# A change to a kernel

A Trainium2 kernel in raw Bass. Each change is traced through the code before it is run; then its result is given, and at the end why.

## The inputs

From the reference program:

~~~python
D_MODEL = 1024
BATCH = 1
SEQ = 512
DEPTH = 1
CHUNK = 64
SSD_HEADS = 8
SSD_HEAD_DIM = 64
SSD_WIDTH = SSD_HEADS * SSD_HEAD_DIM
SSD_GROUPS = 2
SSD_STATE = 128
CONV_WIDTH = 4
XBC_WIDTH = SSD_WIDTH + 2 * SSD_GROUPS * SSD_STATE
HGRN_HEADS = 4
HGRN_HEAD_DIM = 128
HGRN_WIDTH = HGRN_HEADS * HGRN_HEAD_DIM
HGRN_BLOCK = 32
MIX_WIDTH = SSD_WIDTH + HGRN_WIDTH
IN_WIDTH = SSD_WIDTH + XBC_WIDTH + SSD_HEADS + 4 * HGRN_WIDTH
N_EXPERT_GROUPS = 4
EXPERTS_PER_GROUP = 4
N_EXPERTS = N_EXPERT_GROUPS * EXPERTS_PER_GROUP
TOP_K = 2
EXPERT_DIM = 256
EPS = 1e-6
kernel_name = "hymba_ssd_hgrn2_hmoe_trunk"
_drawn_inputs = setup_inputs
def setup_inputs(seed: int = 0) -> dict:
    key = jax.random.key(seed)
    ks = jax.random.split(key, 24)
    f32 = jnp.float32
    nrm = lambda k, shp, sc: jax.random.normal(k, shp, f32) * sc
    dt0 = jnp.exp(jax.random.uniform(ks[5], (DEPTH, SSD_HEADS), f32, math.log(1e-3), math.log(1e-1)))
    return {
        "x": nrm(ks[0], (BATCH, SEQ, D_MODEL), 1.0),
        "norm_mix_w": 1.0 + nrm(ks[1], (DEPTH, D_MODEL), 0.02),
        "w_in": nrm(ks[2], (DEPTH, D_MODEL, IN_WIDTH), D_MODEL ** -0.5),
        "conv_w": nrm(ks[3], (DEPTH, CONV_WIDTH, XBC_WIDTH), CONV_WIDTH ** -0.5),
        "conv_b": nrm(ks[4], (DEPTH, XBC_WIDTH), 0.02),
        "dt_bias": dt0 + jnp.log(-jnp.expm1(-dt0)),
        "a_log": jnp.log(jax.random.uniform(ks[6], (DEPTH, SSD_HEADS), f32, 1.0, 16.0)),
        "d_skip": 1.0 + nrm(ks[7], (DEPTH, SSD_HEADS), 0.1),
        "ssd_norm_w": 1.0 + nrm(ks[8], (DEPTH, SSD_WIDTH), 0.02),
        "hgrn_lb_logits": nrm(ks[9], (DEPTH, HGRN_WIDTH), 0.1),
        "hgrn_norm_w": 1.0 + nrm(ks[10], (DEPTH, HGRN_WIDTH), 0.02),
        "w_out": nrm(ks[11], (DEPTH, MIX_WIDTH, D_MODEL), MIX_WIDTH ** -0.5),
        "norm_ffn_w": 1.0 + nrm(ks[12], (DEPTH, D_MODEL), 0.02),
        "router_group": nrm(ks[13], (DEPTH, D_MODEL, N_EXPERT_GROUPS), D_MODEL ** -0.5),
        "router_expert": nrm(ks[14], (DEPTH, D_MODEL, N_EXPERTS), D_MODEL ** -0.5),
        "w_gate": nrm(ks[15], (DEPTH, N_EXPERTS, D_MODEL, EXPERT_DIM), D_MODEL ** -0.5),
        "w_up": nrm(ks[16], (DEPTH, N_EXPERTS, D_MODEL, EXPERT_DIM), D_MODEL ** -0.5),
        "w_down": nrm(ks[17], (DEPTH, N_EXPERTS, EXPERT_DIM, D_MODEL), EXPERT_DIM ** -0.5),
        "final_norm_w": 1.0 + nrm(ks[18], (D_MODEL,), 0.02),
    }
def setup_inputs(seed=0):
    import zlib
    import numpy as np
    out = dict(_drawn_inputs(seed))
    spreads = {}
    factors = {'ssd_norm_w': 3.103, 'hgrn_norm_w': 3.097, 'norm_ffn_w': 2.897, 'final_norm_w': 2.906}
    for name, (base, spread) in spreads.items():
        noise = np.random.default_rng([zlib.crc32(name.encode()), seed]).standard_normal(out[name].shape)
        drawn = base * np.exp(spread * noise) if base else spread * noise
        out[name] = __import__('jax').numpy.asarray(drawn.astype(out[name].dtype))
    for name, factor in factors.items():
        out[name] = (out[name] * factor).astype(out[name].dtype)
    return out
~~~

## The kernel

This version passes the check below. Parts that the changes do not touch are left out, as marked.

~~~python
from contextlib import ExitStack
import concourse.bass as bass
from concourse import mybir
ALU = mybir.AluOpType
ACT = mybir.ActivationFunctionType
AX_X = mybir.AxisListType.X
F32 = mybir.dt.float32
F32R = mybir.dt.float32r
BF16 = mybir.dt.bfloat16
F16 = mybir.dt.float16
I32 = mybir.dt.int32
U32 = mybir.dt.uint32
P = 128
UNIT = 2048
EPS = 1e-6
BLK = 32
# ... lines 17 to 21 left out
        self.eng, self.sem, self.n = eng, sem, 0
# ... lines 23 to 26 left out
    def link(self, ins):
        self.mark(ins)
        self.eng.wait_ge(self.sem, self.n)
    def sync(self, n=None):
        self.eng.wait_ge(self.sem, self.n if n is None else n)
def trunk(nc, x, norm_mix_w, w_units, w_dt, conv_w, conv_b, dt_bias, a_log, d_skip, ssd_norm_w, hgrn_lb_logits,
          hgrn_norm_w, norm_ffn_w, w_cols, w_router, w_gate_up, w_down, final_norm_w, out):
    _, T, D = x.shape
    TT = T // P
    KD = D // P
    CONV = conv_w.shape[1]
    SH = dt_bias.shape[1]
# ... lines 39 to 43 left out
    GS = 2
    HPG = SH // GS
    GW = SW // GS
    MT = (SW + HW) // P
    NE = w_gate_up.shape[0]
    G = w_router.shape[1] // KD - NE
    EG = NE // G
    FE = w_gate_up.shape[3] // KD
    assert T == 512 and D == 1024 and XBC == SW + 2 * GS * P and HPG * P == 512 and FE == 256
    UC = UNIT // KD
# ... lines 54 to 61 left out
    n_in = len(units)
    units += [("o", j * UC) for j in range(D // UC)]
    n_front = len(units)
    groups = []
    unit_end = []
# ... lines 67 to 69 left out
    def evacuated(g):
        who = groups[g][1]
        return who, sum(w == who for _, w in groups[:g + 1])
    n_in_groups = unit_end[n_in - 1]
    halves_out = [(n_in, 0), (n_in + 1, 0), (n_in, 1), (n_in + 1, 1)]
# ... lines 75 to 81 stand in the diff
        unit_no.setdefault(kind, []).append(n)
    xgroup = [sum(groups[i][0] == "x" for i in range(g)) for g in range(len(groups))]
    U = unit_no
# ... lines 85 to 99 left out
    RAW = 3
    SPL = 2
# ... lines 102 to 104 left out
    NL = G + NE
    YB = 4
    with ExitStack() as ctx:
        def sb(name, shape, dt=F32):
            return ctx.enter_context(nc.sbuf_tensor(name, shape, dt))
        def sem(name):
            return ctx.enter_context(nc.semaphore(name))
        raw = sb("raw", [P, RAW, UNIT])
        wh = sb("wh", [P, SPL, UNIT], F32R)
        wl = sb("wl", [P, SPL, UNIT], F32R)
        acth = sb("acth", [P, KD * T], F32R)
        actl = sb("actl", [P, KD * T], F32R)
        bc = sb("bc", [P, D])
        Xf = sb("X", [P, HGB * HROW])
        X = Xf[:, 0:TT * D].rearrange("p (t n) -> p t n", t=TT)
        arena = sb("arena", [P, 22528])
        ident = sb("ident", [P, P])
        identb = sb("identb", [P, P], BF16)
        ones = sb("ones", [P, P])
        upto = sb("upto", [P, P])
        negm = sb("negm", [P, P], BF16)
        blockm = sb("blockm", [P, P])
        rows = sb("rows", [P, P])
        cols = sb("cols", [P, 44])
        hc = sb("hc", [P, 40])
# ... lines 130 to 137 stand in the diff
        hidh = sb("hidh", [P, FE], F32R)
        hidl = sb("hidl", [P, FE], F32R)
        eps = sb("eps", [P, 2])
        gate = sb("gate", [P, 2, 2 * UC])
        rt = sb("rt", [P, KD, G + NE])
        reset = sb("reset", [P, 2, T], BF16)
        rth = sb("rth", [P, KD, 2 * NL], F32R)
        turn2 = sb("turn2", [P, 2, UC], F32R)
# ... lines 146 to 150 left out
        W = HH * P
# ... lines 152 to 162 left out
        b32, b128, ep, en, x32, x64, ke = (part(W) for _ in range(7))
        qb = part(2 * W).rearrange("p (b n) -> p b n", b=2)
        sct = part(2 * W).rearrange("p (b n) -> p b n", b=2)
        ket = part(W)
        S = part(W)
        sq = part(W)
        hs, yt = S, x32
        assert ofs[0] <= 22528
        gsq = arena[:, hg0:hg0 + 4 * W]
# ... lines 172 to 177 stand in the diff
        ofs[0] = 0
# ... lines 179 to 213 left out
        before = part(P // 2).bitcast(BF16)
# ... lines 215 to 219 left out
        early = [raw[:, 1, 0:D], raw[:, 1, D:2 * D], arena[:, 0:D], arena[:, D:2 * D]]
# ... lines 221 to 223 left out
        def down_high(e):
# ... lines 225 to 230 stand in the diff
        x_in = [sem(f"x_in{i}") for i in range(TT)]
        bc_in = sem("bc_in")
        const_in = sem("const_in")
        dtw_in = sem("dtw_in")
        raw_in = [sem(f"raw_in{i}") for i in range(RAW)]
        xres_in = sem("xres_in")
        out_st = sem("out_st")
        pool_step = sem("pool_step")
# ... lines 239 to 244 stand in the diff
        ah_ok = sem("ah_ok")
        al_ok = sem("al_ok")
        cols_t = sem("cols_t")
        hc_ok = sem("hc_ok")
        wh_ok = sem("wh_ok")
        wl_ok = sem("wl_ok")
        wlp_ok = sem("wlp_ok")
        grp = sem("grp")
        ev_act = sem("ev_act")
        ev_dve = sem("ev_dve")
        sgm_ok = sem("sgm_ok")
        dtw_h = sem("dtw_h")
        dtw_l = sem("dtw_l")
        dt_f = sem("dt_f")
        dt_c = sem("dt_c")
# ... lines 260 to 263 left out
        cum_mm = sem("cum_mm")
# ... lines 265 to 271 left out
        hg_sb = sem("hg_sb")
# ... lines 273 to 280 left out
        cv_t = sem("cv_t")
# ... lines 282 to 288 stand in the diff
        ss_h = sem("ss_h")
# ... lines 290 to 340 left out
        hid_tr = sem("hid_tr")
        hh_ok = sem("hh_ok")
        hl_ok = sem("hl_ok")
# ... lines 344 to 350 left out
        fin_ok = sem("fin_ok")
# ... lines 352 to 358 stand in the diff
        six_mm = sem("six_mm")
        six_ok = sem("six_ok")
        h2_dram = nc.dram_tensor("h2_dram", (T, HROW), F32, kind="Internal").ap()
        pairs_dram = nc.dram_tensor("pairs_dram", (2 * T, D), F32, kind="Internal").ap()
# ... lines 363 to 380 left out
        def wait_a(eng, r, blocks, half=0):
            eng.wait_ge(wla_ok, r * (2 * NE - 1) + 2 * blocks + half - (blocks >= 2))
        def front_src(u):
            kind, c = units[u]
            return w_units[((co if kind == "o" else 0) + c) // UC]
        def split_by(eng, u):
            if u in pool_units:
                eng.wait_ge(wlp_ok, pool_units.index(u) + 1)
            else:
                eng.wait_ge(wl_ok, u + 1 - sum(n < u for n in pool_units))
        block = ctx.enter_context(nc.Block())
        @block.sync
# ... lines 393 to 402 stand in the diff
                (rows[32:40, :], conv_b[0].rearrange("(f p) -> f p", p=P)),
# ... lines 404 to 407 left out
            ):
# ... lines 409 to 415 stand in the diff
                    sp.dma_start(bc[:, SW:SW + HW], hgrn_norm_w[0:1, :].broadcast_to([P, HW])).then_inc(mixw_in, 16)
                if u >= RAW:
                    split_by(sp, u - RAW)
                sp.dma_start(raw[:, u % RAW, :], front_src(u)).then_inc(raw_in[u % RAW], 16)
# ... lines 420 to 422 left out
            sp.dma_start(bc[:, :], norm_ffn_w[0:1, :].broadcast_to([P, D])).then_inc(bc2_in, 16)
# ... lines 424 to 452 left out
            def load_early(rows_done, first_round=False):
                for j in range(YB):
                    sp.wait_ge(sca_out[j], rows_done)
                if first_round:
# ... lines 457 to 463 stand in the diff
            load_c(0)
# ... lines 465 to 482 left out
            for tt in range(TT):
                sp.dma_start(late[tt], pairs_dram[T + tt * P:T + (tt + 1) * P, :]).then_inc(late_in[tt], 16)
# ... lines 485 to 489 left out
        def _(pool):
            ch = Chain(pool, pool_step)
# ... lines 492 to 500 stand in the diff
            ch.link(gp.memset(blockm[:, :], 1.0))
            for m in (ident, identb):
                gp.affine_select(out=m[:, :], in_=m[:, :], compare_op=ALU.not_equal, fill=1.0, base=0,
                                 pattern=[[-1, P]], channel_multiplier=1)
            gp.affine_select(out=upto[:, :], in_=upto[:, :], compare_op=ALU.is_ge, fill=0.0, base=0,
# ... lines 506 to 511 stand in the diff
            gp.affine_select(out=bm, in_=bm, compare_op=ALU.is_ge, fill=0.0, base=0,
                             pattern=[[-BLK, P // BLK], [0, BLK]], channel_multiplier=1)
            gp.memset(reset[:, 0, :].rearrange("p (n c) -> p n c", c=BLK)[:, :, 0:1], 0.0)
# ... lines 515 to 521 stand in the diff
                                 ALU.subtract).then_inc(wlp_ok, 1)
            def weigh_gate(n, j):
                pool.wait_ge(ev_dve, evacuated(unit_end[U["g"][n]] - 2 + j)[1])
                c, t2 = slice(n * UC, (n + 1) * UC), slice(2 * j, 2 * j + 2)
# ... lines 526 to 532 stand in the diff
# ... lines 533 to 612 left out
        def _(act):
# ... lines 614 to 616 left out
            def round_unit(u):
                act.wait_ge(raw_in[u % RAW], 16 * (u // RAW + 1))
                if u >= SPL:
                    act.wait_ge(grp, unit_end[u - SPL])
                sc.activation(wh[:, u % SPL, :], raw[:, u % RAW, :], ACT.Copy).then_inc(wh_ok, 1)
            def root(dst, sums, scale, e=0):
                return sc.activation(dst, sums, ACT.Sqrt, scale=scale, bias=eps[:, e:e + 1])
            def round_turned(done, tt, banks=None):
                for i in (2 * tt, 2 * tt + 1):
                    act.wait_ge(tr_ok, done + i + 1)
                    half = i % 2
# ... lines 628 to 647 stand in the diff
            for what, n in order:
# ... lines 649 to 728 left out
                elif what == "hg_out":
# ... lines 730 to 733 left out
                    sc.activation(sq, bank[5][:, :], ACT.Square).then_inc(hg_sq, 1)
                elif what == "conv_t":
# ... lines 736 to 738 left out
# ... lines 739 to 746 stand in the diff
# ... lines 747 to 752 left out
                elif what == "roots":
                    act.wait_ge(hg_ev, TT)
# ... lines 755 to 763 stand in the diff
            def squares(s):
                u, tp = halves_out[s]
                act.wait_ge(ev_dve, evacuated(n_in_groups + s)[1])
# ... lines 767 to 828 left out
            sc.activation(r1[:, 4], r1[:, 5], ACT.Exp).then_inc(e2_ok, 1)
            ch.link(sc.activation(dec[:, 0, 0:1], ident[:, 0:1], ACT.Silu))
            def round_tokens(step, b):
                for h in range(2):
                    act.wait_ge(g_tr, step * 2 + (h + 1))
                    sc.activation(gth[b][:, h * 512:(h + 1) * 512], bank[2 + h][:, :], ACT.Copy).then_inc(gh_ok, 1)
            def silu(step, e):
# ... lines 836 to 841 stand in the diff
                    round_c(r, base, e)
# ... lines 843 to 850 stand in the diff
                elif e + 1 < NE:
                    round_c(r, base, e + 1)
                if e + 1 < NE:
# ... lines 854 to 859 stand in the diff
                act.wait_ge(dn, step * 2 + 4)
                sc.activation(ysb[e % YB][:, 512:1024], bank[6][:, :], ACT.Copy).then_inc(y1_ok, 1)
# ... lines 862 to 886 left out
        def _(dve):
            ve = nc.vector
            ch = Chain(dve, dve_step)
            def rest_turned(done, tt, banks=None):
                for i in (2 * tt, 2 * tt + 1):
                    dve.wait_ge(ah_ok, done + i + 1)
                    half = i % 2
                    src = bank[i if banks is None else banks[half]]
                    ks = slice(4 * half, 4 * half + 4)
                    dst = actl[:, :].rearrange("p (k t) -> p k t", k=KD)[:, ks, tt * P:(tt + 1) * P]
                    hi = acth[:, :].rearrange("p (k t) -> p k t", k=KD)[:, ks, tt * P:(tt + 1) * P].bitcast(F32)
                    ve.tensor_tensor(dst, src[:, :].rearrange("p (k t) -> p k t", k=4), hi,
                                     ALU.subtract).then_inc(al_ok, 1)
# ... lines 900 to 908 left out
            def ssd_normed(tt):
                for gr in range(GS):
                    c = slice(gr * GW, (gr + 1) * GW)
                    ins = ve.scalar_tensor_tensor(X[:, tt, c], X[:, tt, c],
# ... lines 913 to 930 stand in the diff
                if what == "unit":
# ... lines 932 to 974 left out
                elif what == "keys":
                    dve.wait_ge(sgm_ok, 1)
                    for hd in range(HH):
                        ins = ve.tensor_scalar(kk[:, :, hd * P:(hd + 1) * P], kk[:, :, hd * P:(hd + 1) * P],
                                               lb[:, 2, hd:hd + 1], lb[:, 1, hd:hd + 1], ALU.mult, ALU.add)
# ... lines 980 to 988 stand in the diff
# ... lines 989 to 1016 left out
# ... lines 1017 to 1024 stand in the diff
# ... lines 1025 to 1043 left out
                elif what == "hg_operands":
# ... lines 1045 to 1058 left out
                    ve.tensor_tensor(qb[:, i % 2, :], qb[:, i % 2, :], q[:, i, :], ALU.mult).then_inc(hg_ops, 1)
                elif what == "hg_scores":
                    i = n
                    dve.wait_ge(hg_sc, i + 1)
# ... lines 1063 to 1070 stand in the diff
                    ve.tensor_copy(X[:, i, SW:SW + HW], bank[5][:, :]).then_inc(hg_ev, 1)
                    if i + 1 < TT:
                        dve.wait_ge(hg_kv, i + 1)
                        for hd in range(HH):
                            c = slice(hd * P, (hd + 1) * P)
                            ins = ve.scalar_tensor_tensor(S[:, c], S[:, c], dec[:, i % 2, hd:hd + 1], bank[6][:, c],
                                                          ALU.mult, ALU.add)
# ... lines 1078 to 1083 stand in the diff
                        ch.link(ve.memset(hs, 0.0))
                    else:
# ... lines 1086 to 1097 stand in the diff
                    ve.tensor_tensor(xw.rearrange("p (h c) -> p h c", h=SH), xdt.rearrange("p (h c) -> p h c", h=SH),
                                     sm[:, 14, i * SH:(i + 1) * SH].unsqueeze(2).broadcast_to([P, SH, SP]), ALU.mult)
                    dve.wait_ge(ss_exp, i + 1)
# ... lines 1101 to 1289 left out
            def dve_expert(r, base, e, first_round):
                step, b = base + e, e % 2
                if 0 < e < NE - 1:
# ... lines 1293 to 1299 stand in the diff
                    split_c(step + 1, e + 1, 0)
# ... lines 1301 to 1306 left out
            def dve_round(r, base, first_round=False):
# ... lines 1308 to 1325 left out
                ve.tensor_tensor(wl[:, 0, c], raw_a[1][:, c], wh[:, 0, c].bitcast(F32), ALU.subtract).then_inc(wl1_ok, 1)
# ... lines 1327 to 1331 left out
                for e in range(NE):
# ... lines 1333 to 1340 stand in the diff
                dve.wait_ge(ge_ok, 1)
# ... lines 1342 to 1373 left out
        def _(pe):
            te = nc.tensor
            ak = acth[:, :].rearrange("p (k t) -> p k t", k=KD)
            al = actl[:, :].rearrange("p (k t) -> p k t", k=KD)
# ... lines 1378 to 1392 stand in the diff
                    ins = te.matmul(acc_ap, a, b, start=(j == 0), stop=(j == n - 1))
                return ins
# ... lines 1395 to 1401 left out
            def unit(u, g, parts=(0, 1)):
# ... lines 1403 to 1406 left out
                for j in parts:
# ... lines 1408 to 1426 left out
                    ins.then_inc(grp, 1)
                    g += 1
# ... lines 1429 to 1459 stand in the diff
                    if i >= 1:
# ... lines 1461 to 1466 left out
                    for hd in range(HH):
# ... lines 1468 to 1475 left out
                        ins = te.transpose(bank[2][:, c], ke[:, c], ident[:, :])
# ... lines 1477 to 1484 stand in the diff
# ... lines 1485 to 1500 left out
                elif what == "conv_t":
# ... lines 1502 to 1512 left out
                    for tt in range(TT):
                        ins = te.transpose(bank[b][:, tt * P:(tt + 1) * P], src[:, tt * P:(tt + 1) * P], ident[:, :])
# ... lines 1515 to 1520 stand in the diff
# ... lines 1521 to 1524 left out
# ... lines 1525 to 1535 stand in the diff
                                        stop=True)
                    ins.then_inc(ss_mm, 1)
# ... lines 1538 to 1667 left out
            def gate_up_a(r, step, e, b):
                pe.wait_ge(gl_ok, step * 2 + 3)
                pe.wait_ge(hid_ok, step)
                wait_a(pe, r, e, 1)
                gate_up(b, 0, (0, 1), True, False)
                if e == 1:
                    pe.wait_ge(wl1_ok, r + 1)
                else:
                    wait_a(pe, r, e + 1)
                gate_up(b, 0, (2, 3), False, False).then_inc(gu_a, 1)
            def gate_up_b(step, b):
# ... lines 1679 to 1693 stand in the diff
                    gate_up_b(step + 1, 1 - b)
                pe.wait_ge(hl_ok, step + 2)
                pe.wait_ge(wlc_ok, step * 2 + 2)
                c3h = down_high(e).rearrange("p (k n) -> p k n", k=2)
                c3l = down_low(e).rearrange("p (k n) -> p k n", k=2)
                for h in range(2):
                    pe.wait_ge(y0_ok if h == 0 else y1_ok, step + 1)
# ... lines 1701 to 1708 stand in the diff
# ... lines 1709 to 1754 left out
~~~

## The check

Each version is built for the chip and then run in the instruction-level simulator with its race detector on. The run must end, and the outputs must be finite and agree with the reference within bounds. A version can fail by a data race, a semaphore race, a deadlock, NaN or inf, wrong values, a read of memory that it has not written, or a refusal by the build. The simulator fills memory that was never written with NaN and refuses most reads of bytes that still belong to an earlier tile. The race detector takes semaphore waits and drains, with what follows from them, as order. Queue order serves between TensorE's matmuls and transposes, except in the row-tile case below; on another engine it does not order a compute instruction's write after an earlier compute instruction's read, whatever the distance. It also counts as data races, when nothing orders them, two engines on one PSUM bank and 32-partition quadrant, reads included; two matmuls from different row tiles of one tiling mode into one bank and quadrant; and two Pool instructions in which different Q7 cores both read or both write the same 16 partitions, the cores being counted from each operand's start partition. A wait on an engine's compute instruction covers its earlier compute instructions. Most reads of SBUF or PSUM bytes last written under another tensor's name are refused, padding included.

## Change 1, to the kernel above

~~~diff
--- before.py
+++ after.py
@@ -75,7 +75,7 @@
     halves_out += [(u, tp) for u in range(n_in + 2, n_front) for tp in range(2)]
     for u in range(n_in, n_front):
         unit_end[u] = n_in_groups + halves_out.index((u, 1)) + 1
-    pool_units = (0, 1, n_in + 1)
+    pool_units = (0, 1, 11, n_in + 1)
     turn_banks = ((3, 4), (2, 7), (3, 4), (6, 7))
     unit_no = {}
     for n, (kind, _) in enumerate(units):
@@ -130,8 +130,9 @@
         lb = sb("lb", [P, 4, HH])
         bc8 = sb("bc8", [P, 3, SH])
         dtw = sb("dtw", [P, KD * SH])
-        dtwh = sb("dtwh", [P, KD * SH], F32R)
-        dtwl = sb("dtwl", [P, KD * SH], F32R)
+        dtw3 = dtw[:, :].rearrange("p (k n) -> p k n", k=KD)
+        dtwb = sb("dtwb", [P, KD, 2, SH], F32R)
+        fold = sb("fold", [P, SH])
         sm = sb("sm", [P, 16, TT * SH])
         st = sb("st", [P, 6, 24])
         dec = sb("dec", [P, 2, HH])
@@ -172,6 +173,13 @@
         E = arena[:, conv0:conv0 + SH * P]
         xdt = arena[:, conv0 + 1024:conv0 + 1536]
         xw = arena[:, conv0 + 1536:conv0 + 2048]
+        NC = TT * SH
+        pieces = dtw[0:3 * NC, 0:P // 2].bitcast(BF16)
+        taken = rows[0:3 * NC, 0:P // 2].bitcast(BF16)
+        own = rows[0:3 * NC, P // 2:P // 2 + NC]
+        ownb = rows[0:3 * NC, P // 2 + NC:P // 2 + NC + NC // 2].bitcast(BF16)
+        left = ket[0:3 * NC, 0:P]
+        segw = [a.bitcast(BF16)[0:3 * NC, :] for a in (x64, ke, sct[:, 0, :], qb[:, 0, :])]
         sg = q
         sz = X[:, :, 0:SW]
         xres = arena[:, TT * D:2 * TT * D].rearrange("p (t n) -> p t n", t=TT)
@@ -225,6 +233,10 @@
             return wh[:, 0, :] if e == NE - 1 else wch
         def down_low(e):
             return wl[:, 0, :] if e == NE - 1 else wcl
+        def hidden_high(e):
+            return turn2[:, 0, :] if e == NE - 1 else hidh[:, :]
+        def hidden_low(e):
+            return turn2[:, 1, :] if e == NE - 1 else hidl[:, :]
         gth = [acth[:, UNIT + b * D:UNIT + (b + 1) * D] for b in range(2)]
         gtl = [actl[:, UNIT + b * D:UNIT + (b + 1) * D] for b in range(2)]
         bank = [ctx.enter_context(nc.psum_tensor(f"bank{i}", [P, 512], F32)) for i in range(8)]
@@ -239,6 +251,8 @@
         dve_step = sem("dve_step")
         act_step = sem("act_step")
         const_ok = sem("const_ok")
+        ones_ok = sem("ones_ok")
+        bcm_ok = sem("bcm_ok")
         std_ok = sem("std_ok")
         h_ok = sem("h_ok")
         tr_ok = sem("tr_ok")
@@ -282,7 +296,6 @@
         cv_ev = sem("cv_ev")
         gt_th = sem("gt_th")
         ss_mm = sem("ss_mm")
-        ss_seg = sem("ss_seg")
         ss_exp = sem("ss_exp")
         ss_m = sem("ss_m")
         ss_y = sem("ss_y")
@@ -352,7 +365,8 @@
         ra_in, rb_in, rc_in = ([sem(f"{n}{b}") for b in range(WSETS)] for n in ("ra_in", "rb_in", "rc_in"))
         gat_in = [sem(f"gat_in{j}") for j in range(HGB)]
         sca_out = [sem(f"sca_out{j}") for j in range(YB)]
-        early_in = [sem(f"early_in{t}") for t in range(TT)]
+        early_in = sem("early_in")
+        segw_ok = sem("segw_ok")
         late_in = [sem(f"late_in{t}") for t in range(TT)]
         early_ok = sem("early_ok")
         six_v = sem("six_v")
@@ -393,10 +407,9 @@
         def _(sp):
             for tt in range(TT):
                 sp.dma_start(X[:, tt, :], x[0, tt * P:(tt + 1) * P, :]).then_inc(x_in[tt], 16)
-                if tt == 1:
-                    sp.dma_start(bc[:, :], norm_mix_w[0:1, :].broadcast_to([P, D])).then_inc(bc_in, 16)
             sp.dma_start(dtw[:, :], w_dt).then_inc(dtw_in, 16)
-            sp.dma_start(raw[:, 0, :], front_src(0)).then_inc(raw_in[0], 16)
+            for u in range(2):
+                sp.dma_start(raw[:, u, :], front_src(u)).then_inc(raw_in[u], 16)
             n = 0
             for dst, src in (
                 (rows[0:32, :], conv_w[0].rearrange("k (f p) -> (k f) p", p=P)),
@@ -409,7 +422,7 @@
                 sp.dma_start(dst, src).then_inc(const_in, 16)
                 n += 1
             assert n == CONSTS
-            for u in range(1, n_front):
+            for u in range(2, n_front):
                 if u == RAW:
                     sp.wait_ge(h_ok, TT)
                     sp.dma_start(bc[:, 0:SW], ssd_norm_w[0:1, :].broadcast_to([P, SW])).then_inc(mixw_in, 16)
@@ -457,7 +470,7 @@
                     wait_a(sp, 0, NE - 2)
                     sp.wait_ge(wlb_ok, (NE - 2) * 2)
                 for tt in range(TT):
-                    sp.dma_start(early[tt], pairs_dram[tt * P:(tt + 1) * P, :]).then_inc(early_in[tt], 16)
+                    sp.dma_start(early[tt], pairs_dram[tt * P:(tt + 1) * P, :]).then_inc(early_in, 16)
             def sp_later(r, base):
                 sp_round(r, base)
                 load_early(r * (16 * PER_Y) + 16 * PER_Y)
@@ -492,9 +505,10 @@
             gp = nc.gpsimd
             gp.memset(eps[:, 0:1], EPS)
             gp.memset(eps[:, 1:2], 4 * EPS).then_inc(eps_ok, 1)
+            gp.memset(ones[:, :], 1.0).then_inc(ones_ok, 1)
             gp.memset(ident[:, :], 0.0)
+            gp.memset(fold[:, :], 0.0)
             gp.memset(identb[:, :], 0.0)
-            gp.memset(ones[:, :], 1.0)
             gp.memset(upto[:, :], 1.0)
             gp.memset(negm[:, :], 0.0)
             gp.memset(reset[:, :, :], 1.0)
@@ -506,6 +520,9 @@
                              pattern=[[1, P]], channel_multiplier=-1)
             gp.affine_select(out=negm[:, :], in_=negm[:, :], compare_op=ALU.is_ge, fill=NEG, base=0,
                              pattern=[[1, P]], channel_multiplier=-1)
+            for first_row in (0, SH):
+                ch.link(gp.affine_select(out=fold[:, :], in_=fold[:, :], compare_op=ALU.not_equal, fill=1.0,
+                                         base=-first_row, pattern=[[-1, SH]], channel_multiplier=1))
             ch.link(gp.affine_select(out=blockm[:, :], in_=blockm[:, :], compare_op=ALU.is_ge, fill=0.0, base=0,
                                      pattern=[[1, P]], channel_multiplier=-1))
             bm = blockm[:, :].rearrange("p (n c) -> p n c", c=BLK)
@@ -515,7 +532,7 @@
             gp.memset(sct[:, :, :], 0.0)
             gp.memset(reset[:, 1, :].rearrange("p (n c) -> p n c", c=P)[:, :, 0:1], 0.0).then_inc(const_ok, 1)
             pool.wait_ge(dtw_h, 1)
-            gp.tensor_tensor(dtwl[:, :], dtw[:, :], dtwh[:, :].bitcast(F32), ALU.subtract).then_inc(dtw_l, 1)
+            gp.tensor_tensor(dtwb[:, :, 1, :], dtw3, dtwb[:, :, 0, :].bitcast(F32), ALU.subtract).then_inc(dtw_l, 1)
             def split_unit(u):
                 pool.wait_ge(wh_ok, u + 1)
                 gp.tensor_tensor(wl[:, u % SPL, :], raw[:, u % RAW, :], wh[:, u % SPL, :].bitcast(F32),
@@ -526,7 +543,7 @@
                 gp.tensor_tensor(sg[:, t2, c], sg[:, t2, c],
                                  bc[:, SW + n * UC:SW + (n + 1) * UC].unsqueeze(1).broadcast_to([P, 2, UC]),
                                  ALU.mult).then_inc(gw_ok, 1)
-            for u in range(SPL):
+            for u in (*range(SPL), U["z"][1]):
                 split_unit(u)
             pool.wait_ge(mixw_in, 32)
             weigh_gate(0, 0)
@@ -628,20 +645,24 @@
                     src = bank[i if banks is None else banks[half]]
                     dst = acth[:, :].rearrange("p (k t) -> p k t", k=KD)[:, 4 * half:4 * half + 4, tt * P:(tt + 1) * P]
                     sc.activation(dst, src[:, :].rearrange("p (k t) -> p k t", k=4), ACT.Copy).then_inc(ah_ok, 1)
+            act.dma_start(gate[0:1, :, :].rearrange("p a b -> p (a b)"), norm_mix_w[0:1, :]).then_inc(bc_in, 16)
             act.wait_ge(eps_ok, 1)
             root(hidh[:, 0:1], eps[:, 0:1], 1.0)
-            for tt in range(TT):
+            def mean_square(tt):
                 act.wait_ge(x_in[tt], 16)
                 ch.link(sc.activation(arena[:, tt * D:(tt + 1) * D], X[:, tt, :], ACT.Square,
                                       accum_out=st[:, 0, tt:tt + 1]))
                 root(st[:, 2, tt:tt + 1], st[:, 0, tt:tt + 1], 1.0 / D).then_inc(std_ok, 1)
-                if tt >= 2:
-                    round_turned(0, tt - 2)
-            act.wait_ge(dtw_in, 16)
-            sc.activation(dtwh[:, :], dtw[:, :], ACT.Copy).then_inc(dtw_h, 1)
+            for tt in range(TT):
+                mean_square(tt)
+                if tt == TT - 2:
+                    act.wait_ge(dtw_in, 16)
+                    sc.activation(dtwb[:, :, 0, :], dtw3, ACT.Copy).then_inc(dtw_h, 1)
+            round_turned(0, 0)
+            round_turned(0, 1)
+            round_unit(0)
             round_turned(0, TT - 2)
             round_turned(0, TT - 1)
-            round_unit(0)
             round_unit(1)
             g = gates = 0
             used_gate = []
@@ -739,8 +760,12 @@
                     dst = xs[:, :, j * P:(j + 1) * P] if j < 4 else btok[:, :, (j - 4) * P:(j - 3) * P]
                     sc.activation(dst, src, ACT.Copy).then_inc(cv_ev, 1)
                 elif what == "ssd_scores":
-                    act.wait_ge(ss_seg, n + 1)
-                    sc.activation(E, E, ACT.Exp).then_inc(ss_exp, 1)
+                    act.wait_ge(ss_mm, n + 1)
+                    if n >= 1:
+                        act.wait_ge(ss_y, n)
+                    for gr in range(GS):
+                        ins = sc.activation(E[:, gr * 512:(gr + 1) * 512], bank[3 + gr][:, :], ACT.Exp)
+                    ins.then_inc(ss_exp, 1)
                 elif what == "gate":
                     if n == 0:
                         act.wait_ge(hg_exp, TT)
@@ -755,9 +780,9 @@
                     root(st[:, 5, 0:16], st[:, 3, 0:16], 4.0 / P, 1)
                     root(st[:, 5, 16:16 + 3 * GS], st[:, 3, 16:16 + 3 * GS], 1.0 / GW, 1).then_inc(std_ok, 1)
                 elif what == "turn":
-                    if n == 0:
+                    round_turned(2 * TT, n, turn_banks[n])
+                    if n == 1:
                         root(hidh[:, 0:1], eps[:, 0:1], 1.0)
-                    round_turned(2 * TT, n, turn_banks[n])
             root(st[:, 5, 16 + 3 * GS:24], st[:, 3, 16 + 3 * GS:24], 1.0 / GW, 1).then_inc(std_ok, 1)
             round_turned(2 * TT, 2, turn_banks[2])
             round_turned(2 * TT, 3, turn_banks[3])
@@ -836,6 +861,9 @@
                 act.wait_ge(gu_b, step + 1)
                 sc.activation(sil, bank[e % 2][:, 0:FE], ACT.Silu,
                               scale=hg[e % HGB][:, D:D + 1]).then_inc(sil_ok, 1)
+            def round_hidden(step, e):
+                act.wait_ge(hid_tr, step + 1)
+                sc.activation(hidden_high(e), bank[4][:, 0:FE], ACT.Copy).then_inc(hh_ok, 1)
             def act_expert(r, base, e, first_round):
                 step, b = base + e, e % 2
                 if 0 < e < NE - 1:
@@ -843,8 +871,8 @@
                 if e + 2 < NE:
                     act.wait_ge(gu_a, step + 2)
                     round_a(r, e + 2, (0,))
-                act.wait_ge(hid_tr, step + 1)
-                sc.activation(hidh[:, :], bank[4][:, 0:FE], ACT.Copy).then_inc(hh_ok, 1)
+                if e < NE - 1:
+                    round_hidden(step, e)
                 if e + 2 < NE:
                     round_a(r, e + 2, (1,))
                     round_tokens(step + 2, b)
@@ -854,6 +882,8 @@
                     silu(step + 1, e + 1)
                 if e + 2 < NE:
                     round_b(r, e + 2)
+                elif e + 1 < NE:
+                    round_hidden(step + 1, e + 1)
                 act.wait_ge(dn, step * 2 + 3)
                 y_free(act, r, e, first_round)
                 sc.activation(ysb[e % YB][:, 0:512], bank[5][:, :], ACT.Copy).then_inc(y0_ok, 1)
@@ -913,18 +943,35 @@
                                                   st[:, 1, 16 + tt * GS + gr:17 + tt * GS + gr],
                                                   bc[:, c], ALU.mult, ALU.mult)
                 ins.then_inc(yg_ok, 1)
-            for tt in range(TT):
+            def spread(half):
+                dve.wait_ge(bcm_ok, half + 1)
+                ch.link(ve.tensor_copy(bc[:, half * 512:(half + 1) * 512], bank[6 + half][:, :]))
+            def inverse_root(tt):
                 t1 = slice(tt, tt + 1)
                 dve.wait_ge(std_ok, tt + 1)
                 ch.link(ve.reciprocal(st[:, 3, t1], st[:, 2, t1]))
-                if tt == 0:
-                    dve.wait_ge(bc_in, 16)
-                ve.scalar_tensor_tensor(X[:, tt, :], X[:, tt, :], st[:, 3, t1], bc[:, :], ALU.mult,
-                                        ALU.mult).then_inc(h_ok, 1)
-                if tt >= 2:
-                    rest_turned(0, tt - 2)
+            def weigh(tt, c):
+                return ve.scalar_tensor_tensor(X[:, tt, c], X[:, tt, c], st[:, 3, tt:tt + 1], bc[:, c], ALU.mult,
+                                               ALU.mult)
+            spread(0)
+            inverse_root(0)
+            weigh(0, slice(0, 512))
+            spread(1)
+            weigh(0, slice(512, D)).then_inc(h_ok, 1)
+            for tt in (1, 2):
+                inverse_root(tt)
+                weigh(tt, slice(0, D)).then_inc(h_ok, 1)
+            rest_turned(0, 0)
+            rest_turned(0, 1)
+            inverse_root(TT - 1)
+            weigh(TT - 1, slice(0, D)).then_inc(h_ok, 1)
             rest_turned(0, TT - 2)
             rest_turned(0, TT - 1)
+            def place_cum(t):
+                ve.tensor_tensor(segw[t].rearrange("p (h t) -> p h t", h=SH),
+                                 pieces.unsqueeze(1).broadcast_to([3 * NC, SH, P]),
+                                 own[:, t * SH:(t + 1) * SH].unsqueeze(2).broadcast_to([3 * NC, SH, P]),
+                                 ALU.mult).then_inc(segw_ok, 1)
             g = gates = 0
             owed = None
             for what, n in order:
@@ -980,9 +1027,9 @@
                     ch.link(ins)
                 elif what == "dt":
                     dve.wait_ge(dt_f, 1)
-                    ve.tensor_copy(sq[0:SH, :], bank[7][0:SH, :]).then_inc(dt_c, 1)
+                    ve.tensor_copy(sq[0:2 * SH, :], bank[2][0:2 * SH, :]).then_inc(dt_c, 1)
                     dve.wait_ge(cols_t, 1)
-                    ch.link(ve.tensor_copy(cols[:, :], bank[2][:, 0:44]))
+                    ch.link(ve.tensor_copy(cols[:, :], bank[3][:, 0:44]))
                     ve.tensor_scalar(hc[:, :], cols[:, 0:40], 0.5, None, ALU.mult)
                     ve.tensor_tensor(lb[:, 0, :], cols[:, 40:44], cols[:, 40:44], ALU.subtract).then_inc(hc_ok, 1)
                     dve.wait_ge(lb_exp, 1)
@@ -1017,8 +1064,15 @@
                 elif what == "cum":
                     dve.wait_ge(cum_mm, 1)
                     ve.tensor_copy(sm[:, 10, :], bank[7][:, 64:96])
-                    ch.link(ve.tensor_copy(sm[:, 11, :], bank[7][:, 96:128]))
+                    ve.tensor_copy(sm[:, 11, :], bank[7][:, 96:128])
+                    ch.link(ve.tensor_copy(pieces, bank[7][0:3 * NC, 128:256]))
+                    ch.link(ve.tensor_tensor(left, bank[7][0:3 * NC, 128:256], pieces, ALU.subtract))
                     ve.tensor_tensor(sm[:, 14, :], sm[:, 11, :], sm[:, 10, :], ALU.subtract).then_inc(cum_ok, 1)
+                    second, third = slice(NC, 2 * NC), slice(2 * NC, 3 * NC)
+                    ve.tensor_copy(pieces[second, :], left[second, :])
+                    ch.link(ve.tensor_copy(pieces[third, :], left[third, :]))
+                    ch.link(ve.tensor_tensor(left[third, :], left[third, :], pieces[third, :], ALU.subtract))
+                    ch.link(ve.tensor_copy(pieces[third, :], left[third, :]))
                     dve.wait_ge(cum_exp, 1)
                     ch.link(ve.memset(S, 0.0))
                 elif what == "hg_decays":
@@ -1063,8 +1117,16 @@
                     ve.copy_predicated(sct[:, i % 2, :].rearrange("p (h t) -> p h t", h=HH),
                                        blockm[:, :].bitcast(U32).unsqueeze(1).broadcast_to([P, HH, P]),
                                        bank[3][:, :].rearrange("p (h t) -> p h t", h=HH)).then_inc(hg_sa, 1)
+                    if i == TT - 1:
+                        ch.link(ve.tensor_tensor(own, ident[0:3 * NC, 0:NC], ident[0:3 * NC, NC:2 * NC], ALU.add))
+                        ch.link(ve.tensor_tensor(own, own, ident[0:3 * NC, 2 * NC:3 * NC], ALU.add))
+                        ve.tensor_scalar(taken, pieces, -1.0, None, ALU.mult)
+                        ve.tensor_copy(ownb, own)
+                        place_cum(0)
                 elif what == "hg_out":
                     i = n
+                    if i == TT - 1:
+                        place_cum(1)
                     dve.wait_ge(hg_sq, i + 1)
                     ve.tensor_reduce(st[:, 3, i * HH:(i + 1) * HH], sq.rearrange("p (h t) -> p h t", h=HH), AX_X,
                                      ALU.add)
@@ -1078,6 +1140,8 @@
                         ins.then_inc(hg_st, 1)
                 elif what == "ssd_scores":
                     i = n
+                    if i < 2:
+                        place_cum(i + 2)
                     dve.wait_ge(ss_mm, i + 1)
                     if i == 0:
                         dve.wait_ge(cv_ev, 6)
@@ -1086,12 +1150,6 @@
                         dve.wait_ge(ss_h, i)
                         ch.sync()
                     dtv = sm[:, 8, i * SH:(i + 1) * SH]
-                    for gr in range(GS):
-                        cum = sm[:, 10, i * SH + gr * HPG:i * SH + (gr + 1) * HPG]
-                        ins = ve.tensor_tensor(E[:, gr * 512:(gr + 1) * 512].rearrange("p (h t) -> p h t", h=HPG),
-                                               bank[3 + gr][:, :].rearrange("p (h t) -> p h t", h=HPG),
-                                               cum.unsqueeze(2).broadcast_to([P, HPG, P]), ALU.subtract)
-                    ins.then_inc(ss_seg, 1)
                     x3 = xs[:, i, :].rearrange("p (h c) -> p h c", h=SH)
                     ch.link(ve.tensor_tensor(xdt.rearrange("p (h c) -> p h c", h=SH), x3,
                                              dtv.unsqueeze(2).broadcast_to([P, SH, SP]), ALU.mult))
@@ -1293,7 +1351,8 @@
                     split_c(step, e, 0)
                     split_c(step, e, 1)
                 dve.wait_ge(hh_ok, step + 1)
-                ve.tensor_tensor(hidl[:, :], bank[4][:, 0:FE], hidh[:, :].bitcast(F32), ALU.subtract).then_inc(hl_ok, 1)
+                ve.tensor_tensor(hidden_low(e), bank[4][:, 0:FE], hidden_high(e).bitcast(F32),
+                                 ALU.subtract).then_inc(hl_ok, 1)
                 if e + 2 < NE:
                     rest_tokens(step + 2, b)
                 elif e + 1 < NE:
@@ -1333,8 +1392,8 @@
                     dve_expert(r, base, e, first_round)
                 if first_round:
                     gates()
+                dve.wait_ge(early_in, r * (16 * TT) + 16 * TT)
                 for tt in range(TT):
-                    dve.wait_ge(early_in[tt], r * 16 + 16)
                     ve.scalar_tensor_tensor(early[tt], early[tt], r1[:, 10, tt:tt + 1], xres[:, tt, :], ALU.mult,
                                             ALU.add).then_inc(early_ok, 1)
             def gates():
@@ -1378,15 +1437,20 @@
             def keep_warm(n):
                 for _ in range(n):
                     te.matmul(bank[1][:, 0:P], ones[:, :], upto[:, :], start=True, stop=True)
+            pe.wait_ge(ones_ok, 1)
+            pe.wait_ge(bc_in, 16)
+            for half in range(2):
+                te.matmul(bank[6 + half][:, :], ones[0:1, :], gate[0:1, half, :], start=True, stop=True).then_inc(bcm_ok, 1)
             pe.wait_ge(const_ok, 1)
-            for tt in range(TT):
+            def turn_input(tt):
                 pe.wait_ge(h_ok, tt + 1)
                 for half in range(2):
                     for k in range(4):
                         ins = te.transpose(bank[2 * tt + half][:, k * P:(k + 1) * P],
                                            X[:, tt, (4 * half + k) * P:(4 * half + k + 1) * P], ident[:, :])
                     ins.then_inc(tr_ok, 1)
-            pe.wait_ge(al_ok, 2 * TT)
+            for tt in range(TT - 1):
+                turn_input(tt)
             def products(acc_ap, terms):
                 n = len(terms)
                 for j, (a, b) in enumerate(terms):
@@ -1429,31 +1493,64 @@
                 return g
             def constant_columns():
                 pe.wait_ge(const_in, 16 * CONSTS)
-                te.transpose(bank[2][:, 0:44], rows[0:44, :], ident[0:44, 0:44]).then_inc(cols_t, 1)
+                te.transpose(bank[3][:, 0:44], rows[0:44, :], ident[0:44, 0:44]).then_inc(cols_t, 1)
+            def dt_half(th):
+                t = slice(th * 256, (th + 1) * 256)
+                for k in range(KD):
+                    te.matmul(bank[2][0:2 * SH, t], dtwb[:, k, :, :].rearrange("p c n -> p (c n)"), ak[:, k, t],
+                              start=(k == 0), stop=False)
+                    ins = te.matmul(bank[2][0:SH, t], dtwb[:, k, 0, :], al[:, k, t], start=False,
+                                    stop=(k == KD - 1))
+                return ins
+            def first_unit():
+                uh = wh[:, 0, :].rearrange("p (k n) -> p k n", k=KD)
+                ul = wl[:, 0, :].rearrange("p (k n) -> p k n", k=KD)
+                for th in range(2):
+                    t = slice(th * 256, (th + 1) * 256)
+                    pe.wait_ge(al_ok, TT * (th + 1))
+                    pe.wait_ge(dtw_l, 1)
+                    ins = dt_half(th)
+                    if th == 1:
+                        ins.then_inc(dt_f, 1)
+                        constant_columns()
+                    pe.wait_ge(wh_ok, 1)
+                    for j in range(2):
+                        c = slice(j * P, (j + 1) * P)
+                        for k in range(KD):
+                            te.matmul(bank[j][:, t], uh[:, k, c], ak[:, k, t], start=(k == 0), stop=False)
+                            te.matmul(bank[j][:, t], uh[:, k, c], al[:, k, t], start=False, stop=False)
+                        if th == 0 and j == 0:
+                            turn_input(TT - 1)
+                    split_by(pe, 0)
+                    for j in range(2):
+                        c = slice(j * P, (j + 1) * P)
+                        for k in range(KD):
+                            ins = te.matmul(bank[j][:, t], ul[:, k, c], ak[:, k, t], start=False, stop=(k == KD - 1))
+                        if th == 1:
+                            ins.then_inc(grp, 1)
             g = 0
             scored = turned = 0
             for what, n in order:
-                if what == "unit":
+                if what == "unit" and n[0] == 0:
+                    g = 2
+                elif what == "unit":
                     g = unit(n[0], g, n[1])
                 elif what == "dt":
-                    pe.wait_ge(dtw_l, 1)
-                    dh = dtwh[:, :].rearrange("p (k n) -> p k n", k=KD)
-                    dl = dtwl[:, :].rearrange("p (k n) -> p k n", k=KD)
-                    terms = []
-                    for k in range(KD):
-                        terms += [(dh[:, k, :], ak[:, k, :]), (dh[:, k, :], al[:, k, :]), (dl[:, k, :], ak[:, k, :])]
-                    products(bank[7][0:SH, :], terms).then_inc(dt_f, 1)
-                    constant_columns()
+                    first_unit()
                 elif what == "dt_tokens":
                     pe.wait_ge(dt_c, 1)
                     for tt in range(TT):
-                        ins = te.transpose(bank[7][:, tt * SH:(tt + 1) * SH], sq[0:SH, tt * P:(tt + 1) * P],
-                                           ident[0:SH, 0:SH])
+                        ins = te.matmul(bank[7][:, tt * SH:(tt + 1) * SH], sq[0:2 * SH, tt * P:(tt + 1) * P],
+                                        fold[0:2 * SH, :], start=True, stop=True)
                     ins.then_inc(dt_mm, 1)
                 elif what == "cum":
                     pe.wait_ge(dA_ok, 1)
                     te.matmul(bank[7][:, 64:96], upto[:, :], sm[:, 1, :], start=True, stop=True)
-                    te.matmul(bank[7][:, 96:128], ones[:, :], sm[:, 1, :], start=True, stop=True).then_inc(cum_mm, 1)
+                    te.matmul(bank[7][:, 96:128], ones[:, :], sm[:, 1, :], start=True, stop=True)
+                    for c in range(3):
+                        ins = te.matmul(bank[7][c * NC:(c + 1) * NC, 128:256], sm[:, 1, :], upto[:, :], start=True,
+                                        stop=True)
+                    ins.then_inc(cum_mm, 1)
                 elif what == "hg_scores":
                     i = n
                     pe.wait_ge(hg_ops, i + 1)
@@ -1477,8 +1574,8 @@
                     ins.then_inc(hg_sc, 1)
                 elif what == "hg_out":
                     i = n
-                    if i == 0:
-                        pe.wait_ge(ev_act, evacuated(unit_end[U["i"][1]] - 1)[1])
+                    if i in (0, 2):
+                        pe.wait_ge(ev_act, evacuated(unit_end[U["i"][1]] - 2 + i // 2)[1])
                     pe.wait_ge(hg_sa, i + 1)
                     pe.wait_ge(hg_sb, i + 1)
                     if i >= 1:
@@ -1515,6 +1612,7 @@
                     ins.then_inc(cv_t, 1)
                 elif what == "ssd_scores":
                     i = n
+                    pe.wait_ge(segw_ok, i + 1)
                     if i == 0:
                         pe.wait_ge(hg_sa, TT)
                         pe.wait_ge(hg_sb, TT)
@@ -1525,11 +1623,12 @@
                     for gr in range(GS):
                         te.matmul(bank[3 + gr][:, :], identb[:, :], negm[:, :].unsqueeze(1).broadcast_to([P, HPG, P]),
                                   start=True, stop=False, skip_group_check=True)
-                        for hd in range(HPG):
-                            col = i * SH + gr * HPG + hd
-                            te.matmul(bank[3 + gr][:, hd * P:(hd + 1) * P],
-                                      sm[:, 1, col:col + 1].broadcast_to([P, P]), upto[:, :], start=False,
-                                      stop=(hd == HPG - 1), skip_group_check=True)
+                        te.matmul(bank[3 + gr][:, :], reset[0:3 * NC, 1, 1:2].broadcast_to([3 * NC, P]),
+                                  segw[i][:, gr * 512:(gr + 1) * 512], start=False, stop=False,
+                                  skip_group_check=True)
+                        te.matmul(bank[3 + gr][:, :], taken,
+                                  ownb[:, i * SH + gr * HPG:i * SH + (gr + 1) * HPG].unsqueeze(2).broadcast_to(
+                                      [3 * NC, HPG, P]), start=False, stop=True, skip_group_check=True)
                     for gr in range(GS):
                         t = slice(i * P, (i + 1) * P)
                         ins = te.matmul(bank[2][:, gr * P:(gr + 1) * P], bct[:, gr, t], bct[:, GS + gr, t], start=True,
@@ -1679,15 +1778,18 @@
                 pe.wait_ge(gl_ok, step * 2 + 4)
                 pe.wait_ge(wlb_ok, step * 2 + 2)
                 gate_up(b, 1, range(4), False, True).then_inc(gu_b, 1)
-            def pe_expert(r, base, e):
-                step, b = base + e, e % 2
-                if e + 1 < NE:
-                    gate_up_a(r, step + 1, e + 1, 1 - b)
+            def turn_hidden(step):
                 pe.wait_ge(hid_ok, step + 2)
                 pe.wait_ge(hl_ok, step + 1)
                 for k in range(2):
                     ins = te.transpose(bank[4][:, k * P:(k + 1) * P], hid[:, k * P:(k + 1) * P], ident[:, :])
                 ins.then_inc(hid_tr, 1)
+            def pe_expert(r, base, e):
+                step, b = base + e, e % 2
+                if e + 1 < NE:
+                    gate_up_a(r, step + 1, e + 1, 1 - b)
+                if e < NE - 1:
+                    turn_hidden(step)
                 if e + 2 < NE:
                     turn_tokens(r, base, e + 2)
                 if e + 1 < NE:
@@ -1701,8 +1803,11 @@
                     terms = []
                     for k in range(2):
                         c, n = slice(k * P, (k + 1) * P), slice(h * 512, (h + 1) * 512)
-                        terms += [(hidh[:, c], c3h[:, k, n]), (hidh[:, c], c3l[:, k, n]), (hidl[:, c], c3h[:, k, n])]
+                        hh, hl = hidden_high(e)[:, c], hidden_low(e)[:, c]
+                        terms += [(hh, c3h[:, k, n]), (hh, c3l[:, k, n]), (hl, c3h[:, k, n])]
                     products(bank[5 + h][:, :], terms).then_inc(dn, 1)
+                    if e == NE - 2 and h == 0:
+                        turn_hidden(step + 1)
             def pe_round(r, base):
                 find_all(r)
                 keep_warm(8)
~~~

### Trace

1. Hunks in order.
 - `pool_units` gains 11.
 - `dtwh`/`dtwl` become `dtwb`; `fold` is new.
 - `pieces` (in `dtw`), `taken`/`own`/`ownb` (in `rows`), `left` (in `ket`) and `segw` (in `x64`, `ke`, `sct[:,0]`, `qb[:,0]`) are new views.
 - The hidden of the last expert moves to `turn2`.
 - `ones_ok`, `bcm_ok`, `segw_ok` are added, `ss_seg` goes, `early_in` becomes one semaphore.
 - SP: the norm_mix load leaves, and raw units 0 and 1 load early.
 - Pool: `ones` first, `fold` built, the split of `U["z"][1]` added.
 - ACT: `gate` row DMA, new start order, Exp straight from banks 3 and 4, `turn` root moved, `round_hidden`.
 - DVE: `spread`, new start order, bf16 pieces, `place_cum`, subtraction removed.
 - PE: broadcast matmuls, `first_unit`, `fold` matmul, three cum copies, finer `hg_out` wait, new segment matmuls, `turn_hidden`.

2. `bc` broadcast. The row has 1024 floats and `gate[0:1]` holds 2*512. PE waits `ones_ok` 1 and `bc_in` 16, then writes banks 6 and 7. DVE waits `bcm_ok` 1, then 2, and copies each bank. Could `turn_input(3)` overwrite banks 6 and 7 first? It waits `h_ok` 4, which follows both linked copies. SP reloads `bc` only after `h_ok` TT. Closed.

3. Start order, as a possible deadlock.
 - ACT takes four mean squares, so `std_ok` reaches 4, with `dtwb` high after tile 2.
 - DVE gives `h_ok` 1 to 3, then waits `ah_ok` up to 4.
 - PE turns tiles 0 to 2, so `tr_ok` is 6. ACT's `round_turned(0,0)` and `(0,1)` need 4.
 - DVE raises `al_ok` to 4, then `h_ok` to 4.
 - PE's `first_unit` at th=0 needs `al_ok` 4, `dtw_l` 1 and `wh_ok` 1; the last comes from `round_unit(0)` right after tile 1. It then turns tile 3.
 - Tiles 2 and 3 follow, and th=1 waits `al_ok` 8.

 No cycle.

4. PSUM in `first_unit`. At th=0 banks 0, 1 and 2 are written. They held tiles 0 and 1, whose last reader is DVE's subtraction, covered by `al_ok` 4. Tokens 0:256 are exactly those tiles. Bank 3 takes the constant columns at th=1, also free.
 Does the second start in a bank damage half 0? The Trainium skill's PSUM page says a first matmul clears the written-bits of the whole bank and quadrant but leaves data. Half 0 gets no more additions, so it keeps its sums. `grp` rises by 2 at th=1 and `g = 2`. That unit 0 has two groups in banks 0 and 1 lies in omitted lines.

5. `dt` accumulation. Rows 0:16 receive [high; low] times `ak`; rows 0:8 also receive high times `al`. The start at k=0 covers all 16 rows, and the later writes use the same quadrant and columns, so they add. No matmul that itself writes rows 8:16 carries a stop; the stop is on rows 0:8 of the same bank and quadrant. The PSUM page says the last flag has no observable effect, and the printed rules name no check on it; a group check is a residual doubt. DVE copies 16 rows into `sq`. `fold` has ones at p=n and p=n+8, so the matmul adds both halves per head. `fold` is zeroed, selected twice with links, and covered by `const_ok`.

6. Pieces. The three matmuls write 32 partitions each at 0, 32 and 64 of bank 7, columns 128:256. These are different column tiles of one full row tile. DVE copies all 96 rows to bf16, links, subtracts into `left` and links. Rows 32:64 take bf16 of the remainder; rows 64:96 subtract once more. Each read of `left` follows a linked write. `dtw` has 64 floats per row, which is 128 bf16; its Pool read precedes `dtw_l`, then PE, then `dt_f`, which DVE waited for. `cum_ok` fires after the last bank 7 read. Closed.

7. `own`, `taken`, `ownb`. `rows` was read by the constant transpose, and DVE waited `cols_t`. Columns 0:64, 64:96 and 96:112 are disjoint and below 128. The two `own` additions are linked; `taken` and `ownb` precede `place_cum(0)`, so `segw_ok` 1 covers both for PE.

8. `segw` storage. Each W=512 floats is 1024 bf16 = 8*128.
 - Tile 1 in `ke`: the DVE waited `hg_sc` 4, which PE raises after the transposes of `ke`.
 - Tiles 2 and 3 in `sct[:,0]` and `qb[:,0]`: their last PE reader is hg_out 2. DVE's `hg_out` 3 waits `hg_sq` 4, behind PE's output 3.
 - Tile 0 in `x64`: its users are omitted, but DVE waited `hg_sc` 4, which PE raises after it waited `hg_ops` 4 and read tile 3's operands.

 PE waits `segw_ok` i+1; counts 1 to 4 are raised in order.

9. Segment value. `reset[...,1,1:2]` is 1, since only column 0 of each 128 is zeroed. The first new matmul sums the three pieces at column t into every partition; the second gives minus the pieces at s. With `negm` this is cum[t]-cum[s], masked for t<s, as the removed upto product and subtraction gave. All operands are bf16 with fp32 sums; three pieces hold about 24 bits. K=96 starts at partition 0 and its start matmul covers the bank.

10. Removed `ss_seg`. ACT now waits `ss_mm` n+1, and from n=1 `ss_y` n, before overwriting `E`. `ss_y` comes from PE after it consumed the masked product, so DVE's use is behind it. At n=0 the old `cv_ev` 6 wait protected `E`; `cv_ev` is ACT's own, and PE's earlier transposes are covered by `ss_mm`. DVE no longer reads banks 3 and 4, so ACT is alone there. PE's wait before rewriting them is omitted; DVE's product waits `ss_exp`, so a wait on that product would cover ACT's read.

11. Pool unit 11. `split_unit(11)` waits `wh_ok` 12; ACT issued that after `grp` unit_end[9], so `wl` slot 1 is free. Its `wlp_ok` is 3 and `split_by` computes index 2 + 1 = 3. This relies on z's second unit being 11, and on no earlier unit needing `weigh_gate`; the unit list is omitted. `weigh_gate` writes `sg = q`, which is a late buffer.

12. `hg_out` waits at i=0 and 2 on the two halves of the i unit. Token halves match `weigh_gate`'s `2 * j` slicing; whether both halves belong to ACT is omitted.

13. Last expert, e=14, step s. PE does h=0 of the down product, then `turn_hidden(s+1)`: it needs `hid_ok` s+3, from the silu of 15 that ACT issues before `round_hidden(s+1, 15)`, and `hl_ok` s+2. ACT then waits `hid_tr` s+2 and writes `turn2[:,0]`, while PE still reads `hidh` for h=1: separate buffers, no overlap. DVE at e=15 waits `hh_ok` s+2 and writes `turn2[:,1]`. Bank 4 is free because `hl_ok` s+2 follows DVE's read. No cycle.

14. `early_in`. Four DMAs of 16 give 64 per round; DVE waits r*64+64, the full total, so partial completions cannot satisfy it. The next round's loads follow `sca_out` of that round.

15. Forecast. No printed line yields a fault. The riskiest new access is ACT's write of `E` without DVE in front, closed by `act.wait_ge(ss_mm, n + 1)` and `act.wait_ge(ss_y, n)`. Residual doubt sits in omitted unit order and rows 8:16 of bank 2. A pass is expected.

Verdict before the run: it passes the check (chance of passing: 73 in 100).

### Result

The version passed the check. It also gave the right result on a Trainium2 chip.

## Why change 1 passed

A near version failed with a data race:

~~~text
RaceCondition: Single-core race (core 0)
WRITE(arena) without proper synchronization with prior op WRITE(arena) which is Activation instruction #121, but this WRITE is only synchronized with Activation instructions through #117.
Prior Instruction I-1378 : ACT Activation out=[dt.float32@arena_set+20992:[[22528, 128], [1, 512]]] in=[dt.float32@bank2_set:[[512, 128], [1, 512]], 0, 1, 0] func=ActivationFunctionType.Copy  update:S[hg_sb]++1
Current Instruction I-2988 : DVE TensorTensor out=[dt.bfloat16@arena_set+41984:[[45056, 96], [1, 1024]]] in=[dt.bfloat16@dtw_set:[[128, 96], [0, 8], [1, 128]], dt.float32@rows_set+16:[[128, 96], [1, 8], [0, 128]]] op=AluOpType.mult  update:S[segw_ok]++1
~~~

From that version to this one (the hunks that bear on the fault; 4 others are left out):

~~~diff
--- before.py
+++ after.py
@@ -176,7 +176,9 @@
         NC = TT * SH
         pieces = dtw[0:3 * NC, 0:P // 2].bitcast(BF16)
-        own = rows[0:3 * NC, 0:NC]
+        taken = rows[0:3 * NC, 0:P // 2].bitcast(BF16)
+        own = rows[0:3 * NC, P // 2:P // 2 + NC]
+        ownb = rows[0:3 * NC, P // 2 + NC:P // 2 + NC + NC // 2].bitcast(BF16)
         left = ket[0:3 * NC, 0:P]
-        segw = [a.bitcast(BF16)[0:3 * NC, :] for a in (x64, ke, ket, qb[:, 0, :])]
+        segw = [a.bitcast(BF16)[0:3 * NC, :] for a in (x64, ke, sct[:, 0, :], qb[:, 0, :])]
         sg = q
         sz = X[:, :, 0:SW]
@@ -963,4 +968,9 @@
             rest_turned(0, TT - 2)
             rest_turned(0, TT - 1)
+            def place_cum(t):
+                ve.tensor_tensor(segw[t].rearrange("p (h t) -> p h t", h=SH),
+                                 pieces.unsqueeze(1).broadcast_to([3 * NC, SH, P]),
+                                 own[:, t * SH:(t + 1) * SH].unsqueeze(2).broadcast_to([3 * NC, SH, P]),
+                                 ALU.mult).then_inc(segw_ok, 1)
             g = gates = 0
             owed = None
@@ -1111,11 +1121,11 @@
                         ch.link(ve.tensor_tensor(own, ident[0:3 * NC, 0:NC], ident[0:3 * NC, NC:2 * NC], ALU.add))
                         ch.link(ve.tensor_tensor(own, own, ident[0:3 * NC, 2 * NC:3 * NC], ALU.add))
-                        for t in range(TT):
-                            ve.tensor_tensor(segw[t].rearrange("p (h t) -> p h t", h=SH),
-                                             pieces.unsqueeze(1).broadcast_to([3 * NC, SH, P]),
-                                             own[:, t * SH:(t + 1) * SH].unsqueeze(2).broadcast_to([3 * NC, SH, P]),
-                                             ALU.mult).then_inc(segw_ok, 1)
+                        ve.tensor_scalar(taken, pieces, -1.0, None, ALU.mult)
+                        ve.tensor_copy(ownb, own)
+                        place_cum(0)
                 elif what == "hg_out":
                     i = n
+                    if i == TT - 1:
+                        place_cum(1)
                     dve.wait_ge(hg_sq, i + 1)
                     ve.tensor_reduce(st[:, 3, i * HH:(i + 1) * HH], sq.rearrange("p (h t) -> p h t", h=HH), AX_X,
@@ -1131,4 +1141,6 @@
                 elif what == "ssd_scores":
                     i = n
+                    if i < 2:
+                        place_cum(i + 2)
                     dve.wait_ge(ss_mm, i + 1)
                     if i == 0:
~~~

The place most likely to break is the reuse of HGRN scratch as bf16 `segw`. The near version put tile 2's operand in `ket` and wrote all four operands in the `hg_scores` branch, behind `dve.wait_ge(hg_sc, i + 1)`. PE raises `hg_sc` after the `ke` transposes into bank 2, but ACT then copies bank 2 out and raises `hg_sb`. Nothing printed makes DVE wait for that copy.

The message shows it: ACT writes from fp32 element 20992, DVE from bf16 element 41984, and 41984 / 2 = 20992. Both cover 512 floats. The message says only `arena`, but its second input starts at element 16 of `rows`, which is `own[:, 2 * SH:3 * SH]`; so the write is `segw[2]`, and that is `ket` in the near version.

Here `segw[2]` is `sct[:, 0, :]`, so DVE no longer writes over that copy. Slot 0 serves tiles 0 and 2; DVE and ACT fill it, and PE reads it in `hg_out`. `place_cum(i + 2)` runs in `ssd_scores`, after the last `hg_out`'s `dve.wait_ge(hg_sq, i + 1)`, which is 4. ACT's square reads PE's fourth output, so PE's tile 2 reads are over; the same wait covers `qb[:, 0, :]`. That `hg_out` 3 precedes `ssd_scores` 0 rests on the unprinted `order`.

The rule, from the check's text: a write needs a semaphore path from the other engine's earlier access.

The trace in hindsight. The forecast was right. Step 8 decided it: it placed tiles 2 and 3 behind `hg_sq` 4, exactly what the near version lacked for its `ket` operand. Step 15 instead ranked ACT's write of `E` as the riskiest access; step 10 closes that.

Steps 4, 10, 11 and 12 rest in part on omitted lines, as they say; step 8 says so for `x64`, but also relies on the unprinted `order`. The pass settles step 5's doubt for this build: rows 8:16 of bank 2, with no stop on a matmul that itself writes them, were not refused. It also shows no wrong result from unit 11's split or the finer `hg_out` wait. The near version was not run on a chip here.

To carry over. When a retired scratch buffer is reused, find its last access on each other engine and the wait that covers it: a wait on PE's transposes (`hg_sc`) does not cover ACT's later copy of their result (`hg_sb`).
